# A change to a kernel

A Trainium2 kernel in raw Bass. Each change is traced through the code before it is run; then its result is given, and at the end why.

## The inputs

From the reference program:

~~~python
D_MODEL = 1024
BATCH = 1
SEQ = 256
DEPTH = 2
HEAD_DIM = 64
NSA_HEADS = 8
NSA_KV_HEADS = 2
NSA_GROUP = NSA_HEADS // NSA_KV_HEADS
MOBA_HEADS = 8
MIX_WIDTH = (NSA_HEADS + MOBA_HEADS) * HEAD_DIM
ROT_DIM = HEAD_DIM // 4
ROPE_THETA = 500000.0
CMP_LEN = 32
CMP_STRIDE = 16
CMP_HIDDEN = 256
SLC_BLOCK = 64
SLC_TOPN = 16
WINDOW = 512
MOBA_BLOCK = 256
MOBA_TOPK = 3
Q_BLOCK = 128
SLC_CHUNK = 128
MOBA_CHUNK = 32
D_FF = 2816
EPS = 1e-6
NEG = -1e30
FORCE_BONUS = 1e4
NSA_Q_COLS = NSA_HEADS * HEAD_DIM
NSA_KV_COLS = 3 * 2 * NSA_KV_HEADS * HEAD_DIM
NSA_GATE_COLS = NSA_HEADS * 3
MOBA_COLS = 3 * MOBA_HEADS * HEAD_DIM
IN_COLS = NSA_Q_COLS + NSA_KV_COLS + NSA_GATE_COLS + MOBA_COLS
A_HEADS = 8
IDX_HEADS = 4
IDX_DIM = 64
TOPK_MAX = 256
B_HEADS = 4
B_VDIM = 2 * HEAD_DIM
D_A = A_HEADS * HEAD_DIM
D_B = B_HEADS * B_VDIM
FFN_HIDDEN = -(-8 * D_MODEL // (3 * 256)) * 256
ROPE_THETA_2 = 10000.0
DENSE_Q_BLOCK = 128
SPARSE_Q_BLOCK = 32
POS_OFFSET_MAX = 4096
def setup_inputs(seed=0):
    out = dict(first_inputs(seed))
    for name, value in second_inputs(seed + 1).items():
        if name != "x":
            out[name + "_2"] = value
    return out
def setup_inputs(seed=0):
    import zlib
    import numpy as np
    out = dict(_drawn_inputs(seed))
    spreads = {}
    factors = {'pos_ck': 4.485,
     'norm_ffn2': 2.704,
     'a_q_norm_2': 8.0,
     'a_k_norm_2': 8.0,
     'idx_k_norm_2': 3.909,
     'b_q_norm_2': 6.398,
     'b_k_norm_2': 6.788,
     'b_subln_2': 3.718,
     'ffn_norm_2': 2.725}
    for name, (base, spread) in spreads.items():
        noise = np.random.default_rng([zlib.crc32(name.encode()), seed]).standard_normal(out[name].shape)
        drawn = base * np.exp(spread * noise) if base else spread * noise
        out[name] = __import__('jax').numpy.asarray(drawn.astype(out[name].dtype))
    for name, factor in factors.items():
        out[name] = (out[name] * factor).astype(out[name].dtype)
    return out
~~~

## The kernel

This version passes the check below. Parts that the changes do not touch are left out, as marked.

~~~python
import math
from contextlib import ExitStack
import concourse.bass as bass
from concourse import mybir
import numpy as np
ALU = mybir.AluOpType
ACT = mybir.ActivationFunctionType
AX = mybir.AxisListType
F32 = mybir.dt.float32
F32R = mybir.dt.float32r
I32 = mybir.dt.int32
P = 128
SEQ = 256
TT_ = SEQ // P
DM = 1024
KC = DM // P
# ... lines 17 to 19 left out
DEPTH = 2
# ... lines 21 to 24 left out
SLOTS = 4
UNIT = 2048
# ... lines 27 to 32 left out
U_UP, U_DOWN, U_OUT = 2 * FT, FT, 4
P1_FFN1 = 0
P1_WIN = P1_FFN1 + U_UP + U_DOWN
# ... lines 36 to 44 left out
GAIN_FFN1, GAIN_MIX, GAIN_FFN2, GAIN_ATTN, GAIN_FFN, GAIN_FINAL = (2 * KC * k for k in range(6))
PAIRS1, PAIRS2 = 12, 8
TJ1, TJ2 = 11, 10
STAGES1, STAGES2 = 12, 14
# ... lines 49 to 55 left out
    def index(self, p, it=0):
        return it * SLOTS + (self.base + p)
    def loads(self, p, it=0):
        return (it + ((self.base + p) // SLOTS + 1)) * 32
    def used(self, p, it=0):
        return self.index(p, it) + 1 + SLOTS
    def freed(self, p, it=0):
# ... lines 63 to 67 left out
def build(nc, I, out):
    L = DEPTH
    with ExitStack() as ctx:
        def sb(name, shape, dt=F32):
            return ctx.enter_context(nc.sbuf_tensor(name, shape, dt))
        def sem(name):
            return ctx.enter_context(nc.semaphore(name))
        raw = sb("raw", [P, SLOTS, UNIT])
        w_hi = sb("w_hi", [P, SLOTS, UNIT], F32R)
        w_lo = sb("w_lo", [P, SLOTS, UNIT], F32R)
# ... lines 78 to 103 left out
        region_end = sb("region_end", [P, 13800])
        att = sb("att", [P, 2304])
        ident = sb("ident", [P, P])
        causal = sb("causal", [P, 384])
# ... lines 108 to 114 stand in the diff
        rot1 = sb("rot1", [P, 2, 16])
        neg_max = sb("neg_max", [P, 4, 2])
        sums = sb("sums", [P, 4, 2])
# ... lines 118 to 134 left out
        cmp_max = sb("cmp_max", [P, 16])
        pos_i = sb("pos_i", [P, 2], I32)
        pos_f = sb("pos_f", [P, 2])
        inv_f = sb("inv_f", [P, 32])
# ... lines 139 to 144 stand in the diff
        m8 = sb("m8", [P, 2, 8])
        twice1 = tt1[:, 10:14, :].rearrange("p a n -> p (a n)").rearrange("p (i k e d) -> p i k e d", i=2, k=4, e=2)
        squares2 = proj2[:, 0, GATES2:GATES2 + DM]
        rot_tmp = [proj2[:, 0, GATES2 + DM + 512 * k:GATES2 + DM + 512 * k + 512] for k in range(2)]
# ... lines 149 to 156 left out
        flat = att[:, 992:992 + 960].rearrange("p (k c g n) -> p k c g n", k=2, c=16, g=2)
        ps = ctx.enter_context(nc.psum_tensor("ps", [P, 8, 512], F32))
        loaded = [sem(f"loaded{s}") for s in range(SLOTS)]
        units_hi = sem("units_hi")
# ... lines 161 to 166 stand in the diff
        params2_loaded = sem("params2_loaded")
        bias_loaded = sem("bias_loaded")
# ... lines 169 to 174 stand in the diff
        squares = sem("squares")
        mean_sq = sem("mean_sq")
        roots = sem("roots")
# ... lines 178 to 230 left out
        rope_arg = sem("rope_arg")
        rope_sin = sem("rope_sin")
# ... lines 233 to 281 left out
        PARTS = ((0, 0), (0, 1), (1, 0), (1, 1))
        BANK1 = ((0, 1), (2, 3), (0, 1), (2, 3), (0, 1), (0, 1))
        STAGE_BANKS = (4, 5, 6, 7)
# ... lines 285 to 300 left out
        def _(sp):
            def load(st, p, pieces, it=0):
                sp.wait_ge(units_split, st.freed(p, it))
                assert len(pieces) == 2
                for dst, src in pieces:
                    sp.dma_start(dst, src).then_inc(loaded[st.slot(p)], 16)
            def rows_of(w, l, r0, n, c0, m):
                return w[bass.ds(l, 1), r0:r0 + n * P, c0:c0 + m].rearrange("a (c p) m -> p (a c) m", p=P)
            def slot4(st, p):
# ... lines 310 to 316 stand in the diff
                        load(st, p, [
                            (slot4(st, p)[:, :, 256 * k:256 * k + 256],
# ... lines 319 to 326 stand in the diff
                for u in range(U_DOWN):
                    wide(st, l, p0 + U_UP + u, wd, 256 * u)
            def wide(st, l, p, w, r0):
                load(st, p, [(slot2(st, p)[:, c:c + 1, :], rows_of(w, l, r0 + P * c, 1, 0, DM)) for c in range(2)])
            def win_loads(st, l, p0, w, tiles):
                for n, (c0, m) in enumerate(tiles):
                    for j in range(2):
# ... lines 334 to 356 stand in the diff
                sp.dma_start(pos_rows[16:32, :], I["pos_cv"][bass.ds(l, 1)].rearrange("a (c j) d -> (a c) (j d)", j=2))\
                    .then_inc(params1_loaded, 16)
                for d in range(2):
# ... lines 360 to 381 left out
            for l in range(L):
                st = stream2(l)
                sp.wait_ge(c_evac, 2 * L + 1)
                sp.wait_ge(par_free, l + 1)
                at = 0
                for name, m in (("a_q_norm_2", 64), ("a_k_norm_2", 64), ("idx_k_norm_2", 64), ("b_q_norm_2", 64),
# ... lines 388 to 391 left out
                    sp.dma_start(par2[:, at:at + m], src.broadcast_to([P, m])).then_inc(params2_loaded, 16)
                    at += m
                win_loads(st, l, P2_WIN, I["w_in_2"], WIN2[:2])
                sp.wait_ge(squares, l * 2 + 7)
                sp.dma_start(proj2[:, 1, GATES2:GATES2 + 2 * DM],
                             I["gate_bias_2"][bass.ds(l, 1)].broadcast_to([P, 2 * DM])).then_inc(bias_loaded, 16)
# ... lines 398 to 405 left out
            for i in range(2):
                sp.wait_ge(x_ready, 2 * (7 + 2 * L) + i + 1)
                sp.dma_start(out[0, P * i:P * i + P, :], x[:, i, :]).then_inc(x_stored, 16)
            sp.wait_ge(x_stored, 32)
        @block.gpsimd
        def _(pool):
# ... lines 412 to 421 left out
            select(causal[:, 0:P], [[-1, P]], 0, -NEG, ALU.is_ge)
            select(causal[:, 2 * P:3 * P], [[-1, P]], 0, -NEG, ALU.is_ge)
            select(cmask[:, :, :], [[P, 2], [-16, 16]], -31, NEG, ALU.is_ge)
# ... lines 425 to 430 stand in the diff
                    pool.wait_ge(proj_dve, l * len(WIN1) + n)
                def rotate(c0, n):
                    a = proj1[:, :, c0:c0 + n * DH].rearrange("p i (h d) -> p i h d", d=DH)
# ... lines 434 to 445 left out
                pool.sem_inc(wait_over, 1)
# ... lines 447 to 450 left out
                pool.sem_inc(twice_ready, 1)
# ... lines 452 to 454 left out
                pool.sem_inc(rot_ready, 1)
                projected(3)
                rotate(1024, 2)
                pool.sem_inc(rot_ready, 1)
                projected(4)
                rotate(1304, 8)
                pool.sem_inc(rot_ready, 1)
                projected(5)
                rotate(1816, 8)
                pool.sem_inc(rot_ready, 1)
            for l in range(L):
                def rotate2(c0, n, tabs, scale=None):
# ... lines 467 to 472 left out
                    if scale is not None:
                        pool.wait_ge(head_sq, scale[1])
# ... lines 475 to 480 left out
                    if scale is not None:
                        pool.wait_ge(head_scale, scale[1])
# ... lines 483 to 486 left out
                pool.wait_ge(rope_sin, 2)
# ... lines 488 to 494 left out
                for q, (n, c0, m0, g) in enumerate(HEAD_NORMS):
# ... lines 496 to 504 left out
                    pool.sem_inc(rot_ready, 1)
# ... lines 506 to 510 left out
                pool.sem_inc(yb_sq, 1)
# ... lines 512 to 518 left out
                pool.sem_inc(yb_ready, 1)
                pool.sem_inc(par_free, 1)
        @block.scalar
        def _(act):
            def split(st, p, it=0, m=None, c=4):
                s = st.slot(p)
                act.wait_ge(loaded[s], st.loads(p, it))
                act.wait_ge(units_used, st.freed(p, it))
                src, dst = raw[:, s, :], w_hi[:, s, :]
                if m is not None:
                    src, dst = (a.rearrange("p (c n) -> p c n", c=c)[:, :, 0:m] for a in (src, dst))
                nc.scalar.activation(dst, src, ACT.Copy).then_inc(units_hi, 1)
            def square(X, i, dump=xn, col=0):
                act.wait_ge(x_ready, X * 2 + (i + 1))
                nc.scalar.activation(dump[:, i, :], x[:, i, :], ACT.Square, accum_out=ss[:, col + i:col + i + 1])
            def squared():
                nc.scalar.drain()
                act.sem_inc(squares, 1)
            def root(N, m=2):
                act.wait_ge(mean_sq, N + 1)
                nc.scalar.activation(rstd[:, 0:m], ss[:, 0:m], ACT.Sqrt).then_inc(roots, 1)
                act.wait_ge(rstd_ready, N + 1)
            def turned_in(st, S, gain, X, p, banks=STAGE_BANKS):
                stage(S, gain, PARTS[:2], banks=banks)
                square(X, 0)
                split(st, p + 2)
                stage(S, gain, PARTS[2:], first=2, banks=banks)
                square(X, 1)
                squared()
                split(st, p + 3)
            def stage(S, gain=None, parts=PARTS, first=0, banks=STAGE_BANKS):
                for n, (i, g) in enumerate(parts, first):
                    act.wait_ge(stage_T, S + (n + 1))
                    bank = ps[:, banks[2 * i + g], :].rearrange("p (c t) -> p c t", c=4)
                    tok = slice(P * i, P * i + P)
                    if gain is None:
                        o = nc.scalar.activation(aT_hi[:, 4 * g:4 * g + 4, tok], bank, ACT.Copy)
                    else:
                        for c in range(4):
# ... lines 558 to 564 stand in the diff
                    else:
                        for j in range(2):
                            split(st, pt + 2 + j, it)
                    act.wait_ge(units_used, st.used(pt + 1, it))
                    b = pt // 2 - p0 // 2
                    for i in range(2):
                        o = nc.scalar.activation(sil[:, b % 2, i], ps[:, 2 * (b % 2) + i, 0:256], ACT.Silu,
                                                 scale=rstd[:, i:i + 1])
                    o.then_inc(silu_done, 1)
                    if not first:
                        keep(t - 1, b + 1)
                def keep(t, b):
                    act.wait_ge(g_T, F * FT + t + 1)
                    nc.scalar.activation(gT_hi[:, bass.ds(t * 2, 2), :],
                                         ps[:, 4 + b % 2, :].rearrange("p (c n) -> p c n", c=2), ACT.Copy)\
                        .then_inc(gT_hi_done, 1)
                for t in range(3):
                    tile(t, p0 + 2 * t, first=(t == 0))
                with act.Fori(0, 4) as it:
                    tile(it * 2 + 3, p0 + 6, it)
                    tile(it * 2 + 4, p0 + 8, it)
# ... lines 586 to 610 stand in the diff
                    c0, m = WIN1[n]
                    act.wait_ge(tile_half, l * 6 + (n + 1))
                    dst, src = proj1[:, 0, c0:c0 + m], ps[:, BANK1[n][0], 0:m]
                    if n == 1:
                        dst, src = paired(dst), src.rearrange("p (g r d) -> p g r d", g=2, d=DH)
                    nc.scalar.activation(dst, src, ACT.Copy, scale=rstd[:, 0:1]).then_inc(proj_act, 1)
                def item(k):
                    tj(T, k, tt1[:, ITEM1[k]:ITEM1[k] + 2, :], TBANK1[k], -1.0 if k in NEGATED1 else 1.0)
                def exps(k):
                    for e in range(2):
# ... lines 621 to 626 left out
                        act.sem_inc(pair_exp, 1)
                def probs_turned(k):
# ... lines 629 to 631 left out
                    nc.scalar.activation(pair_pT[k % 2][:, 0, :], ps[:, 6, 0:384], ACT.Copy).then_inc(pair_T_act, 1)
                def out_hi(n, bank, c0, m):
                    nc.scalar.activation(aT_hi[:, n:n + m // SEQ, :], ps[:, bank, c0:c0 + m]
                                         .rearrange("p (c t) -> p c t", t=SEQ), ACT.Copy).then_inc(outT_hi, 1)
# ... lines 636 to 684 left out
                nc.scalar.activation(flat_cex, flat_csc, ACT.Exp, scale=DH ** -0.5).then_inc(c_exp, 1)
# ... lines 686 to 691 left out
                nc.scalar.activation(pcT[:, 0:P], ps[:, 6, 384:512], ACT.Copy).then_inc(cT_ready_act, 1)
# ... lines 693 to 715 left out
            for l in range(L):
                st = stream2(l)
                B = l * STAGES2 + STAGES1 * L
                N, W, T = l * 2 + 6, l * 11, l * TJ2 + TJ1 * L
                J, O = l * PAIRS2 + PAIRS1 * L, l * 2 + 4 * L
                if l == 0:
# ... lines 722 to 736 left out
                    for i in range(2):
                        nc.scalar.activation(x[:, i, :], xn[:, i, :], ACT.Copy, scale=rstd[:, 2 + i:3 + i])\
                            .then_inc(x_ready, 1)
# ... lines 740 to 744 left out
                def evac(n):
                    c0, m = WIN2[n]
                    act.wait_ge(tile_half, l * 11 + (12 + n + 1))
                    nc.scalar.activation(proj2[:, 0, c0:c0 + m], ps[:, BANK2[n][0], 0:m], ACT.Copy,
                                         scale=rstd[:, 0:1]).then_inc(proj_act, 1)
                    act.wait_ge(units_used, st.used(P2_WIN + 2 * n + 1))
                    nc.scalar.activation(proj2[:, 1, c0:c0 + m], ps[:, BANK2[n][1], 0:m], ACT.Copy,
                                         scale=rstd[:, 1:2]).then_inc(tile_done, 1)
                def head_squares(q):
# ... lines 754 to 758 left out
                    else:
# ... lines 760 to 763 left out
                        act.sem_inc(head_sq, 1)
# ... lines 765 to 895 left out
        def _(dve):
            V = nc.vector
            def split(st, p, it=0, m=None, c=4):
                s = st.slot(p)
                dve.wait_ge(units_hi, st.index(p, it) + 1)
                a, h, o = raw[:, s, :], w_hi[:, s, :].bitcast(F32), w_lo[:, s, :]
                if m is not None:
                    a, h, o = (v.rearrange("p (c n) -> p c n", c=c)[:, :, 0:m] for v in (a, h, o))
                V.tensor_tensor(o, a, h, ALU.subtract).then_inc(units_split, 1)
            def norm(N):
                dve.wait_ge(squares, N + 1)
                V.tensor_scalar(ss[:, 0:2], ss[:, 0:2], 1.0 / DM, EPS, ALU.mult, ALU.add).then_inc(mean_sq, 1)
                dve.wait_ge(roots, N + 1)
                V.reciprocal(rstd[:, 0:2], rstd[:, 0:2]).then_inc(rstd_ready, 1)
                V.drain()
            def two_norms(N):
                dve.wait_ge(squares, N + 1)
# ... lines 913 to 915 left out
                V.scalar_tensor_tensor(ss[:, 0:2], ss[:, 2:4], EPS, ss[:, 0:2], ALU.mult, ALU.add).then_inc(mean_sq, 1)
                dve.wait_ge(roots, N + 1)
                V.reciprocal(rstd[:, 0:4], rstd[:, 0:4]).then_inc(rstd_ready, 1)
                V.drain()
            def stage(S, gain=None, parts=PARTS, first=0, banks=STAGE_BANKS):
                for n, (i, g) in enumerate(parts, first):
                    dve.wait_ge(stage_hi, S + (n + 1))
                    bank = ps[:, banks[2 * i + g], :].rearrange("p (c t) -> p c t", c=4)
                    tok = slice(P * i, P * i + P)
                    hi = aT_hi[:, 4 * g:4 * g + 4, tok].bitcast(F32)
                    if gain is None:
                        o = V.tensor_tensor(aT_lo[:, 4 * g:4 * g + 4, tok], bank, hi, ALU.subtract)
                    else:
                        for c in range(4):
                            o = V.scalar_tensor_tensor(aT_lo[:, 4 * g + c, tok], bank[:, c],
                                                       gain_cols[:, gain + 4 * g + c:gain + 4 * g + c + 1], hi[:, c],
                                                       ALU.mult, ALU.subtract)
                    o.then_inc(stage_ready, 1)
            def residual(st, R, p_last, scale, S=None, gain=None, src=((0, 1), (2, 3)), banks=STAGE_BANKS,
                         final=False):
                for i in range(2):
                    if i == 0:
                        dve.wait_ge(down_done, R + 1)
# ... lines 939 to 943 left out
                    o.then_inc(x_ready, 1)
# ... lines 945 to 948 left out
                    if i == 0 and S is not None:
                        stage(S, gain, PARTS[:2], banks=banks)
            def turned_in(st, S, gain, p, banks=STAGE_BANKS):
# ... lines 952 to 958 stand in the diff
                    else:
                        for j in range(2):
                            split(st, pt + 2 + j, it)
                    b = pt // 2 - p0 // 2
                    dve.wait_ge(silu_done, F * FT + t + 1)
                    for i in range(2):
                        o = V.scalar_tensor_tensor(gg[:, b % 2, i], ps[:, 2 * (b % 2) + i, 256:512],
                                                   rstd[:, i:i + 1], sil[:, b % 2, i], ALU.mult, ALU.mult)
                    o.then_inc(g_ready, 1)
                    if not first:
                        keep(t - 1, b + 1)
                def keep(t, b):
                    dve.wait_ge(gT_hi_done, F * FT + t + 1)
                    V.tensor_tensor(gT_lo[:, bass.ds(t * 2, 2), :],
                                    ps[:, 4 + b % 2, :].rearrange("p (c n) -> p c n", c=2),
                                    gT_hi[:, bass.ds(t * 2, 2), :].bitcast(F32), ALU.subtract).then_inc(gT_ready, 1)
                for t in range(3):
                    tile(t, p0 + 2 * t, first=(t == 0))
                with dve.Fori(0, 4) as it:
                    tile(it * 2 + 3, p0 + 6, it)
                    tile(it * 2 + 4, p0 + 8, it)
# ... lines 980 to 985 stand in the diff
            def tj(T, k, dst, bank, sign=1.0):
                dve.wait_ge(tj_done, T + k + 1)
                V.tensor_scalar(dst, ps[:, bank, 0:dst.shape[1] * SEQ].rearrange("p (c n) -> p c n", n=SEQ),
                                sign, None, ALU.mult).then_inc(tj_dve, 1)
            dve.sem_inc(units_split, SLOTS)
            dve.sem_inc(par_free, 1)
            dve.sem_inc(c_evac, 1)
            C1 = 6.28125
# ... lines 994 to 1043 stand in the diff
                T, J, O = l * TJ1, l * PAIRS1, l * 4
                def evac(n):
                    c0, m = WIN1[n]
                    dve.wait_ge(units_used, st.used(win1_unit(n) + 1))
# ... lines 1048 to 1066 left out
                def masked(k):
# ... lines 1068 to 1070 left out
                    dve.sem_inc(wait_over, 1)
# ... lines 1072 to 1096 left out
                def out_lo(part, n, bank, c0, m):
                    dve.wait_ge(outT_hi, O + (part + 1))
                    V.tensor_tensor(aT_lo[:, n:n + m // SEQ, :], ps[:, bank, c0:c0 + m]
                                    .rearrange("p (c t) -> p c t", t=SEQ),
                                    aT_hi[:, n:n + m // SEQ, :].bitcast(F32), ALU.subtract).then_inc(outT_ready, 1)
# ... lines 1102 to 1113 left out
                dve.sem_inc(flat_ready, 1)
# ... lines 1115 to 1128 left out
                dve.sem_inc(wait_over, 1)
# ... lines 1130 to 1165 left out
                V.tensor_tensor(vc_heads[:, :, :, :].rearrange("p m g d -> p (m g) d"), heads(ps[:, 7, 416:480], 8),
                                lanes(head_mask[:, :], DH), ALU.mult).then_inc(kv_c_ready, 1)
                dve.sem_inc(c_evac, 2)
# ... lines 1169 to 1178 left out
                V.tensor_tensor(flat_csc, flat_csc, lanes(cmp_max[:, :], 16), ALU.subtract).then_inc(cs_shifted, 1)
# ... lines 1180 to 1231 left out
                ffn(st, l * 2 + 1, l * 3 + 2, l * 3 + 2, P1_FFN2, [(after, 0, 0, m), (after, 1, 0, m)],
                    S=(l + 1) * STAGES1, gain=GAIN_FFN1 + (l + 1) * KC if l + 1 < L else GAIN_ATTN,
                    final=l + 1 == L)
            for l in range(L):
                st = stream2(l)
                B = l * STAGES2 + STAGES1 * L
                N = l * 2 + 6
# ... lines 1239 to 1254 left out
                W, T = l * 11, l * TJ2 + TJ1 * L
# ... lines 1256 to 1310 left out
                def probs(k):
# ... lines 1312 to 1314 left out
                    for i, (c, n) in enumerate(((0, P), (P, 2 * P))):
                        p0, p1 = (pair_p[:, k % 2, e, c:c + n] for e in range(2))
# ... lines 1317 to 1322 left out
                    if k < 4:
                        V.drain()
                        for i, (c, n) in enumerate(((0, P), (P, 2 * P))):
                            p0, p1 = (pair_p[:, k % 2, e, c:c + n] for e in range(2))
# ... lines 1327 to 1333 left out
                def sparse_lo(h):
                    dve.wait_ge(outT_hi, O + (h + 1))
                    V.tensor_tensor(ya_lo[:, 2 * h:2 * h + 2, :], ps[:, 2 + h, :].rearrange("p (c t) -> p c t", t=SEQ),
                                    ya_hi[:, 2 * h:2 * h + 2, :].bitcast(F32), ALU.subtract).then_inc(outT_ready, 1)
# ... lines 1338 to 1417 left out
                dve.wait_ge(rot_ready, l * 5 + (4 * L + 5))
# ... lines 1419 to 1435 left out
                V.tensor_scalar(ms[:, 0:8], ms[:, 0:8], 1.0 / P, EPS, ALU.mult, ALU.add).then_inc(yb_ms, 1)
# ... lines 1437 to 1468 left out
                if l == 0:
                    dve.wait_ge(x_ready, 2 * 8)
# ... lines 1471 to 1474 left out
                ffn(st, l + 4, l * 2 + 7, l * 2 + 7, P2_FFN, [] if last else [(after, 0, 0, m), (after, 1, 0, m)],
                    scale=1.0, S=None if last else B + STAGES2, gain=None if last else GAIN_ATTN + (l + 1) * KC)
        @block.tensor
        def _(pe):
# ... lines 1479 to 1483 left out
            def split_ready(st, p, it=0):
                pe.wait_ge(units_split, st.index(p, it) + (1 + SLOTS))
# ... lines 1486 to 1490 left out
            def stage(src, ready, n, i, banks=STAGE_BANKS):
                pe.wait_ge(ready, n * 2 + (i + 1))
                turned(src, i, 0, banks)
                turned(src, i, 1, banks)
            def second_half(src, ready, n, banks=STAGE_BANKS):
                return lambda j, k: stage(src, ready, n, 1, banks) if (j, k) == (0, 2) else None
# ... lines 1497 to 1503 stand in the diff
                    if S is not None:
# ... lines 1505 to 1510 stand in the diff
                        if i == 1 and c == 3:
                            o.then_inc(units_used, 1)
                        if half is not None and (j, i, c) == (1, 0, 3):
# ... lines 1514 to 1531 left out
            def wide_pair(st, p, src_hi, src_lo, k0, ready, late):
                for i in range(2):
                    for d in range(2):
# ... lines 1535 to 1537 left out
                        for n in range(2):
                            for c in range(2):
# ... lines 1540 to 1543 left out
                                o = three(ps[:, 2 * i + n, :], src_hi[:, k, P * i:P * i + P],
                                          src_lo[:, k, P * i:P * i + P], w_hi[:, st.slot(p + d), w:w + 512],
                                          w_lo[:, st.slot(p + d), w:w + 512], False, d == 1 and c == 1)
                        if i == 1:
# ... lines 1548 to 1554 stand in the diff
                        pe.wait_ge(g_ready, F * FT + t - 1)
                    full_k(st, S if stat == 0 else None, pt, it, (2 * (b % 2), 2 * (b % 2) + 1), 512,
                           second_half(x, x_ready, X, banks) if stat == 0 else None)
                def turn(t, b, stat=None):
                    pe.wait_ge(g_ready, F * FT + t + 1)
                    if stat is None or stat >= 2:
                        pe.wait_ge(gT_ready, F * FT + t - 1)
                    for c in range(2):
                        for i in range(2):
                            o = nc.tensor.transpose(ps[:, 4 + b % 2, SEQ * c + P * i:SEQ * c + P * i + P],
                                                    gg[:, b % 2, i, P * c:P * c + P], ident[:, :])
                    o.then_inc(g_T, 1)
                def both(t, pt, it=0, stat=None):
                    tile(t, pt, it, stat)
                    b = pt // 2 - p0 // 2
                    if stat is None or stat >= 1:
                        turn(t - 1, b + 1, None if stat is None else stat - 1)
                for t in range(3):
                    both(t, p0 + 2 * t, 0, t)
# ... lines 1574 to 1579 stand in the diff
                         between=(lambda: turn(FT - 1, FT - 1)) if u == 0 else None)
                wide_pair(st, p0 + U_UP + U_DOWN - 2, gT_hi, gT_lo, 2 * (U_DOWN - 2),
                          lambda i, d: pe.wait_ge(gT_ready, F * FT + (U_DOWN - 1 + d)) if i == 0 else None,
                          (lambda: stage(x, x_ready, nxt, 0)) if nxt is not None else None)
            def tjobs(T, ks, jobs, src, tbank=lambda k: 4 + k % 4):
                for k in ks:
                    for e, c0 in enumerate(jobs[k]):
                        for i in range(2):
# ... lines 1588 to 1592 left out
                                block_in = src[:, i, c0:c0 + P]
                            o = nc.tensor.transpose(ps[:, tbank(k), SEQ * e + P * i:SEQ * e + P * i + P],
                                                    block_in, ident[:, :])
# ... lines 1596 to 1608 stand in the diff
                    pe.wait_ge(proj_dve, W + n)
                def turn(ks):
                    tjobs(T, ks, TJOBS1, proj1, lambda k: TBANK1[k])
# ... lines 1612 to 1631 left out
                def pair_pv(k):
# ... lines 1633 to 1635 left out
                    first = k in (0, 4, 8, 10)
# ... lines 1637 to 1645 left out
                def beside_kv(j, k):
                    if (j, k) == (0, 2):
                        stage(x, x_ready, l * 3 + 1, 1)
                        pe.wait_ge(params1_loaded, (l + 1) * 80)
                        pe.sem_inc(wait_over, 1)
                        nc.tensor.transpose(ps[:, 3, 0:32], pos_rows[:, :], ident[0:32, 0:32]).then_inc(pos_T, 1)
# ... lines 1652 to 1704 left out
                def beside_mk(j, k):
# ... lines 1706 to 1712 left out
                    if at == 6:
                        pe.wait_ge(pair_T_act, J + 5)
                        pe.sem_inc(wait_over, 1)
# ... lines 1716 to 1845 left out
            for l in range(L):
                st = stream2(l)
                T, W, A, D = l * TJ2 + TJ1 * L, l * 11, l * 5 + 10, l * 5 + 12
                B, J, O = l * STAGES2 + STAGES1 * L, l * PAIRS2 + PAIRS1 * L, l * 2 + 4 * L
# ... lines 1850 to 1856 left out
                def turn(ks):
# ... lines 1858 to 2000 left out
                first = second_half(x, x_ready, 6 if l == 0 else l * 2 + 7)
# ... lines 2002 to 2067 left out
def shape_constants():
    f = np.float32
    inv1 = np.power(f(500000.0), -(np.arange(0, 16, 2, dtype=f) / f(16))).astype(f)
    ang = np.arange(SEQ, dtype=f)[:, None] * inv1[None, :]
# ... lines 2072 to 2090 left out
~~~

## The check

Each version is built for the chip and then run in the instruction-level simulator with its race detector on. The run must end, and the outputs must be finite and agree with the reference within bounds. A version can fail by a data race, a semaphore race, a deadlock, NaN or inf, wrong values, a read of memory that it has not written, or a refusal by the build. The simulator fills memory that was never written with NaN and refuses most reads of bytes that still belong to an earlier tile.

## Change 1, to the kernel above

~~~diff
--- before.py
+++ after.py
@@ -108,7 +108,8 @@
         cmask = sb("cmask", [P, 2, 16])
         cvalid = sb("cvalid", [P, 2, 16])
         head_mask = sb("head_mask", [P, 8])
-        gain_rows = sb("gain_rows", [88, P])
+        first_rows = sb("first_rows", [2 * KC, P])
+        gain_rows = sb("gain_rows", [88 - 2 * KC, P])
         gain_cols = sb("gain_cols", [P, 88])
         ss = sb("ss", [P, 4])
         rstd = sb("rstd", [P, 4])
@@ -139,6 +140,7 @@
         cs2 = sb("cs2", [P, 2, 2, 32])
         rg = sb("rg", [P, 5, 4, 2, 32])
         row_gain = rg[:, :, :, :, :].rearrange("p a b c d -> p (a b c d)")[:, 0:DM]
+        rope_tmp = rg[:, :, :, :, :].rearrange("p a b c d -> p (a b c d)")[:, DM:DM + 256]
         ms = sb("ms", [P, 66])
         lam = sb("lam", [P, 3])
         iw = sb("iw", [P, 2, 4])
@@ -161,6 +163,8 @@
         units_split = sem("units_split")
         units_used = sem("units_used")
         rope_loaded = sem("rope_loaded")
+        x_loaded = sem("x_loaded")
+        first_gains_loaded = sem("first_gains_loaded")
         setup_loaded = sem("setup_loaded")
         final_gain_loaded = sem("final_gain_loaded")
         params1_loaded = sem("params1_loaded")
@@ -169,6 +173,8 @@
         x_stored = sem("x_stored")
         consts_ready = sem("consts_ready")
         gains_T = sem("gains_T")
+        half_hi = sem("half_hi")
+        half_split = sem("half_split")
         gains_ready = sem("gains_ready")
         x_ready = sem("x_ready")
         final_scaled = sem("final_scaled")
@@ -310,7 +316,7 @@
                 return raw[:, st.slot(p), :].rearrange("p (c n) -> p c n", c=4)
             def slot2(st, p):
                 return raw[:, st.slot(p), :].rearrange("p (c n) -> p c n", c=2)
-            def ffn_loads(st, l, p0, wg, up_off, wu, wd):
+            def ffn_loads(st, l, p0, wg, up_off, wu, wd, first=False):
                 def tile(t, pt, it=0):
                     for j in range(2):
                         p = pt + j
@@ -319,8 +325,10 @@
                              w[bass.ds(l, 1), 512 * j:512 * j + 512, bass.ds(t * 256 + off, 256)]
                              .rearrange("a (c p) m -> p (a c) m", p=P))
                             for k, (w, off) in enumerate(((wg, 0), (wu, up_off)))], it)
-                for t in range(3):
+                for t in range(1 if first else 0, 3):
                     tile(t, p0 + 2 * t)
+                    if first and t == 1:
+                        setup_loads()
                 with sp.Fori(0, 4) as it:
                     tile(it * 2 + 3, p0 + 6, it)
                     tile(it * 2 + 4, p0 + 8, it)
@@ -334,23 +342,34 @@
                         p = p0 + 2 * n + j
                         load(st, p, [(slot4(st, p)[:, 2 * h:2 * h + 2, 0:m],
                                       rows_of(w, l, 512 * j + 256 * h, 2, c0, m)) for h in (1, 0)])
-            sp.dma_start(inv_f[:, :], I["inv_freq2"].broadcast_to([P, 32])).then_inc(rope_loaded, 16)
-            sp.dma_start(pos_i[:, :], I["positions_2"].rearrange("a (i p) -> p (a i)", p=P),
-                         allow_slow_non_contiguous=True).then_inc(rope_loaded, 16)
-            for i in range(2):
-                sp.dma_start(x[:, i, :], I["x"][0, P * i:P * i + P, :]).then_inc(setup_loaded, 16)
-            at = 0
-            for name in ("norm_ffn1", "norm_mix", "norm_ffn2", "attn_norm_2", "ffn_norm_2"):
-                sp.dma_start(gain_rows[at:at + L * KC, :], I[name].rearrange("l (c p) -> (l c) p", p=P))\
+            def ffn1_unit(j):
+                p = P1_FFN1 + j
+                for k, w in enumerate((I["w_ffn1_gate"], I["w_ffn1_up"])):
+                    sp.dma_start(raw[:, j, :].rearrange("p (c n) -> p c n", c=4)[:, :, 256 * k:256 * k + 256],
+                                 w[0:1, 512 * j:512 * j + 512, 0:256].rearrange("a (c p) m -> p (a c) m", p=P))\
+                        .then_inc(loaded[j], 16)
+            sp.dma_start(x[:, 0, :], I["x"][0, 0:P, :]).then_inc(x_loaded, 16)
+            sp.dma_start(first_rows[:, :], I["norm_ffn1"].rearrange("l (c p) -> (l c) p", p=P))\
+                .then_inc(first_gains_loaded, 16)
+            ffn1_unit(0)
+            ffn1_unit(1)
+            sp.dma_start(x[:, 1, :], I["x"][0, P:2 * P, :]).then_inc(x_loaded, 16)
+            def setup_loads():
+                at = 0
+                for name in ("norm_mix", "norm_ffn2", "attn_norm_2", "ffn_norm_2"):
+                    sp.dma_start(gain_rows[at:at + L * KC, :], I[name].rearrange("l (c p) -> (l c) p", p=P))\
+                        .then_inc(setup_loaded, 16)
+                    at += L * KC
+                sp.dma_start(gain_rows[at:at + KC, :], I["norm_final"].rearrange("(c p) -> c p", p=P))\
                     .then_inc(setup_loaded, 16)
-                at += L * KC
-            sp.dma_start(gain_rows[at:at + KC, :], I["norm_final"].rearrange("(c p) -> c p", p=P))\
-                .then_inc(setup_loaded, 16)
-            sp.dma_start(head_mask[:, :], I["head_mask"]).then_inc(setup_loaded, 16)
-            sp.dma_start(rot1[:, :, :], I["rot1"].rearrange("(i p) n -> p i n", p=P)).then_inc(setup_loaded, 16)
+                sp.dma_start(head_mask[:, :], I["head_mask"]).then_inc(setup_loaded, 16)
+                sp.dma_start(rot1[:, :, :], I["rot1"].rearrange("(i p) n -> p i n", p=P)).then_inc(setup_loaded, 16)
+                sp.dma_start(inv_f[:, :], I["inv_freq2"].broadcast_to([P, 32])).then_inc(rope_loaded, 16)
+                sp.dma_start(pos_i[:, :], I["positions_2"].rearrange("a (i p) -> p (a i)", p=P),
+                             allow_slow_non_contiguous=True).then_inc(rope_loaded, 16)
             for l in range(L):
                 st = stream1(l)
-                ffn_loads(st, l, P1_FFN1, I["w_ffn1_gate"], 0, I["w_ffn1_up"], I["w_ffn1_down"])
+                ffn_loads(st, l, P1_FFN1, I["w_ffn1_gate"], 0, I["w_ffn1_up"], I["w_ffn1_down"], l == 0)
                 sp.wait_ge(c_evac, l * 2 + 1)
                 sp.dma_start(pos_rows[0:16, :], I["pos_ck"][bass.ds(l, 1)].rearrange("a (c j) d -> (a c) (j d)", j=2))\
                     .then_inc(params1_loaded, 16)
@@ -425,6 +444,7 @@
             select(cvalid[:, :, :], [[P, 2], [-16, 16]], -31, 0.0, ALU.is_ge)
             nc.gpsimd.drain()
             pool.sem_inc(consts_ready, 1)
+            pool.wait_ge(setup_loaded, 16 * 7)
             for l in range(L):
                 def projected(n):
                     pool.wait_ge(proj_act, l * len(WIN1) + n)
@@ -558,7 +578,7 @@
                             o = nc.scalar.activation(aT_hi[:, 4 * g + c, tok], bank[:, c], ACT.Copy,
                                                      scale=gain_cols[:, gain + 4 * g + c:gain + 4 * g + c + 1])
                     o.then_inc(stage_hi, 1)
-            def ffn(st, F, N, p0, nxt):
+            def ffn(st, F, N, p0, nxt, aside=None):
                 def tile(t, pt, it=0, first=False):
                     if first:
                         root(N)
@@ -586,25 +606,43 @@
                 keep(FT - 1, FT - 1)
                 for u in range(U_DOWN - 2):
                     split(st, p0 + U_UP + 2 + u)
+                    if u == 4 and aside is not None:
+                        aside()
                 for args in nxt:
                     split(*args)
             def tj(T, k, dst, bank, sign=1.0):
                 act.wait_ge(tj_done, T + k + 1)
                 nc.scalar.activation(dst, ps[:, bank, 0:dst.shape[1] * SEQ]
                                      .rearrange("p (c n) -> p c n", n=SEQ), ACT.Copy, scale=sign).then_inc(tj_act, 1)
-            for n in range(2):
-                act.wait_ge(rope_arg, n + 1)
-                nc.scalar.activation(cs2[:, n, :, :], att[:, 64 * n:64 * n + 64].rearrange("p (i f) -> p i f", i=2),
-                                     ACT.Sin).then_inc(rope_sin, 1)
+            def rope():
+                for n in range(2):
+                    act.wait_ge(rope_arg, n + 1)
+                    nc.scalar.activation(cs2[:, n, :, :], rope_tmp[:, 64 * n:64 * n + 64].rearrange("p (i f) -> p i f", i=2),
+                                         ACT.Sin).then_inc(rope_sin, 1)
+            def first_unit():
+                act.wait_ge(loaded[0], 32)
+                for h, signal in enumerate((half_hi, units_hi)):
+                    nc.scalar.activation(w_hi[:, 0, 1024 * h:1024 * h + 1024], raw[:, 0, 1024 * h:1024 * h + 1024], ACT.Copy)\
+                        .then_inc(signal, 1)
             for l in range(L):
                 st = stream1(l)
                 after = stream1(l + 1) if l + 1 < L else stream2(0)
                 if l == 0:
-                    split(st, 0)
                     act.wait_ge(gains_ready, 1)
+                    stage(0, GAIN_FFN1, PARTS[:1])
+                    first_unit()
+                    stage(0, GAIN_FFN1, PARTS[1:2], first=1)
                     split(st, 1)
-                turned_in(st, l * STAGES1, GAIN_FFN1 + l * KC, l * 3, P1_FFN1)
-                ffn(st, l * 2, l * 3, P1_FFN1, [(st, P1_WIN), (st, P1_WIN + 1)])
+                    square(0, 0)
+                    split(st, 2)
+                    stage(0, GAIN_FFN1, PARTS[2:], first=2)
+                    square(0, 1)
+                    squared()
+                    split(st, 3)
+                else:
+                    turned_in(st, l * STAGES1, GAIN_FFN1 + l * KC, l * 3, P1_FFN1)
+                ffn(st, l * 2, l * 3, P1_FFN1, [(st, P1_WIN), (st, P1_WIN + 1)], rope if l == 0 else None)
+                act.wait_ge(gains_ready, 2)
                 turned_in(st, l * STAGES1 + 4, GAIN_MIX + l * KC, l * 3 + 1, P1_WIN)
                 T, J, O = l * TJ1, l * PAIRS1, l * 4
                 def evac(n):
@@ -952,7 +990,7 @@
                 split(st, p + 2)
                 stage(S, gain, PARTS[2:], first=2, banks=banks)
                 split(st, p + 3)
-            def ffn(st, F, R, N, p0, nxt, scale=0.5, S=None, gain=None, final=False):
+            def ffn(st, F, R, N, p0, nxt, scale=0.5, S=None, gain=None, final=False, aside=None):
                 def tile(t, pt, it=0, first=False):
                     if first:
                         norm(N)
@@ -980,6 +1018,8 @@
                 keep(FT - 1, FT - 1)
                 for u in range(U_DOWN - 2):
                     split(st, p0 + U_UP + 2 + u)
+                    if u == 2 and aside is not None:
+                        aside()
                 for args in nxt:
                     split(*args)
                 residual(st, R, p0 + U_UP + U_DOWN - 1, scale, S, gain, final=final)
@@ -994,50 +1034,65 @@
             C2 = float(np.float32(np.round((2 * math.pi - C1) * 2.0 ** 19) / 2.0 ** 19))
             C3 = float(np.float32(2 * math.pi - C1 - C2))
             MAGIC = 12582912.0
-            dve.wait_ge(rope_loaded, 32)
-            V.tensor_copy(pos_f[:, :], pos_i[:, :])
+            def rope():
+                dve.wait_ge(rope_loaded, 32)
+                V.tensor_copy(pos_f[:, :], pos_i[:, :])
+                V.drain()
+                ang = rope_tmp[:, 128:192].rearrange("p (i f) -> p i f", i=2)
+                turns = rope_tmp[:, 192:256]
+                for i in range(2):
+                    V.tensor_scalar(ang[:, i, :], inv_f[:, :], pos_f[:, i:i + 1], None, ALU.mult)
+                V.drain()
+                for n, (turn, shift) in enumerate(((0.25, math.pi / 2), (0.0, 0.0))):
+                    r = rope_tmp[:, 64 * n:64 * n + 64]
+                    V.tensor_scalar(turns, rope_tmp[:, 128:192], 1.0 / (2 * math.pi), turn, ALU.mult, ALU.add)
+                    V.drain()
+                    V.tensor_scalar(turns, turns, MAGIC, None, ALU.add)
+                    V.drain()
+                    V.tensor_scalar(turns, turns, MAGIC, None, ALU.subtract)
+                    V.drain()
+                    V.scalar_tensor_tensor(r, turns, -C1, rope_tmp[:, 128:192], ALU.mult, ALU.add)
+                    V.drain()
+                    V.scalar_tensor_tensor(r, turns, -C2, r, ALU.mult, ALU.add)
+                    V.drain()
+                    V.scalar_tensor_tensor(r, turns, -C3, r, ALU.mult, ALU.add)
+                    V.drain()
+                    V.tensor_scalar(r, r, shift, 3.1415925, ALU.add, ALU.min)
+                    V.drain()
+                    V.tensor_scalar(r, r, -3.1415925, None, ALU.max).then_inc(rope_arg, 1)
+            def other_gains():
+                dve.wait_ge(setup_loaded, 16 * 7)
+                dve.wait_ge(gains_T, 2)
+                V.tensor_copy(gain_cols[:, 2 * KC:88], ps[:, 6, 0:88 - 2 * KC])
+                V.drain()
+                V.tensor_tensor(gain_cols[:, GAIN_ATTN:GAIN_ATTN + KC], gain_cols[:, GAIN_ATTN:GAIN_ATTN + KC],
+                                gain_cols[:, GAIN_FINAL:GAIN_FINAL + KC], ALU.mult).then_inc(gains_ready, 1)
+                V.drain()
+                rope()
+            def first_unit():
+                for h, (ready, signal) in enumerate(((half_hi, half_split), (units_hi, units_split))):
+                    dve.wait_ge(ready, 1)
+                    part = slice(1024 * h, 1024 * h + 1024)
+                    V.tensor_tensor(w_lo[:, 0, part], raw[:, 0, part], w_hi[:, 0, part].bitcast(F32), ALU.subtract)\
+                        .then_inc(signal, 1)
+            dve.wait_ge(x_loaded, 16)
+            dve.sem_inc(x_ready, 1)
+            dve.wait_ge(gains_T, 1)
+            V.tensor_copy(gain_cols[:, 0:2 * KC], ps[:, 0, 0:2 * KC]).then_inc(gains_ready, 1)
             V.drain()
-            ang = att[:, 128:192].rearrange("p (i f) -> p i f", i=2)
-            turns = att[:, 192:256]
-            for i in range(2):
-                V.tensor_scalar(ang[:, i, :], inv_f[:, :], pos_f[:, i:i + 1], None, ALU.mult)
-            V.drain()
-            for n, (turn, shift) in enumerate(((0.25, math.pi / 2), (0.0, 0.0))):
-                r = att[:, 64 * n:64 * n + 64]
-                V.tensor_scalar(turns, att[:, 128:192], 1.0 / (2 * math.pi), turn, ALU.mult, ALU.add)
-                V.drain()
-                V.tensor_scalar(turns, turns, MAGIC, None, ALU.add)
-                V.drain()
-                V.tensor_scalar(turns, turns, MAGIC, None, ALU.subtract)
-                V.drain()
-                V.scalar_tensor_tensor(r, turns, -C1, att[:, 128:192], ALU.mult, ALU.add)
-                V.drain()
-                V.scalar_tensor_tensor(r, turns, -C2, r, ALU.mult, ALU.add)
-                V.drain()
-                V.scalar_tensor_tensor(r, turns, -C3, r, ALU.mult, ALU.add)
-                V.drain()
-                V.tensor_scalar(r, r, shift, 3.1415925, ALU.add, ALU.min)
-                V.drain()
-                V.tensor_scalar(r, r, -3.1415925, None, ALU.max).then_inc(rope_arg, 1)
-            dve.wait_ge(rope_sin, 2)
-            dve.wait_ge(setup_loaded, 16 * 10)
-            dve.wait_ge(gains_T, 1)
-            V.tensor_copy(gain_cols[:, :], ps[:, 0, 0:88])
-            V.drain()
-            V.tensor_tensor(gain_cols[:, GAIN_ATTN:GAIN_ATTN + KC], gain_cols[:, GAIN_ATTN:GAIN_ATTN + KC],
-                            gain_cols[:, GAIN_FINAL:GAIN_FINAL + KC], ALU.mult).then_inc(gains_ready, 1)
-            V.drain()
-            dve.sem_inc(x_ready, 2)
             for l in range(L):
                 st = stream1(l)
                 after = stream1(l + 1) if l + 1 < L else stream2(0)
                 if l == 0:
-                    split(st, 0)
+                    stage(0, GAIN_FFN1, PARTS[:1])
+                    first_unit()
+                    stage(0, GAIN_FFN1, PARTS[1:2], first=1)
+                    dve.wait_ge(x_loaded, 32)
+                    dve.sem_inc(x_ready, 1)
                     split(st, 1)
-                    stage(0, GAIN_FFN1, PARTS[:2])
                 turned_in(st, l * STAGES1, GAIN_FFN1 + l * KC, P1_FFN1)
                 ffn(st, l * 2, l * 3, l * 3, P1_FFN1, [(st, P1_WIN), (st, P1_WIN + 1)],
-                    S=l * STAGES1 + 4, gain=GAIN_MIX + l * KC)
+                    S=l * STAGES1 + 4, gain=GAIN_MIX + l * KC, aside=other_gains if l == 0 else None)
                 turned_in(st, l * STAGES1 + 4, GAIN_MIX + l * KC, P1_WIN)
                 for t in (kflat_hi, kflat_lo, vflat_hi, vflat_lo):
                     V.memset(t[:, 480:578].bitcast(F32), 0.0)
@@ -1497,7 +1552,9 @@
             def full_k(st, S, pt, it, banks, m, beside=None, before=None, half=None):
                 for j, i in ((0, 0), (0, 1), (1, 0), (1, 1)) if S is None else ((0, 0), (1, 0), (0, 1), (1, 1)):
                     p = pt + j
-                    if i == 0:
+                    if i == 0 and (S, j) == (0, 0):
+                        pe.wait_ge(half_split, 1)
+                    elif i == 0:
                         split_ready(st, p, it)
                     if before is not None and j == 0:
                         before(i)
@@ -1505,6 +1562,8 @@
                         pe.wait_ge(stage_ready, S + (1 + 2 * i + j))
                     for c in range(4):
                         k = 4 * j + c
+                        if S == 0 and (j, i, c) == (0, 0, 2):
+                            split_ready(st, p, it)
                         o = three(ps[:, banks[i], 0:m], aT_hi[:, k, P * i:P * i + P], aT_lo[:, k, P * i:P * i + P],
                                   w_hi[:, st.slot(p), 512 * c:512 * c + m], w_lo[:, st.slot(p), 512 * c:512 * c + m],
                                   k == 0, k == KC - 1)
@@ -1548,7 +1607,7 @@
                             o.then_inc(units_used, 1)
                         elif d == 1:
                             o.then_inc(down_done, 1)
-            def ffn(st, F, S, p0, X, nxt=None, banks=STAGE_BANKS):
+            def ffn(st, F, S, p0, X, nxt=None, banks=STAGE_BANKS, aside=None):
                 def tile(t, pt, it=0, stat=None):
                     b = pt // 2 - p0 // 2
                     if stat is None or stat >= 2:
@@ -1574,6 +1633,8 @@
                 with pe.Fori(0, 4) as it:
                     both(it * 2 + 3, p0 + 6, it)
                     both(it * 2 + 4, p0 + 8, it)
+                if aside is not None:
+                    aside()
                 for u in range(U_DOWN - 2):
                     pe.wait_ge(gT_ready, F * FT + u + 1)
                     wide(st, p0 + U_UP + u, u, gT_hi, gT_lo, 2 * u, order=(1, 0) if u == 0 else (0, 1),
@@ -1596,13 +1657,17 @@
                     o.then_inc(tj_done, 1)
             pe.sem_inc(units_used, SLOTS)
             pe.wait_ge(consts_ready, 1)
-            pe.wait_ge(setup_loaded, 16 * 10)
-            nc.tensor.transpose(ps[:, 0, 0:88], gain_rows[:, :], ident[0:88, 0:88]).then_inc(gains_T, 1)
+            pe.wait_ge(first_gains_loaded, 16)
+            nc.tensor.transpose(ps[:, 0, 0:2 * KC], first_rows[:, :], ident[0:2 * KC, 0:2 * KC]).then_inc(gains_T, 1)
             for l in range(L):
                 st = stream1(l)
                 if l == 0:
                     stage(x, x_ready, 0, 0)
-                ffn(st, l * 2, l * STAGES1, P1_FFN1, l * 3, l * 3 + 1)
+                def other_gains():
+                    pe.wait_ge(setup_loaded, 16 * 7)
+                    nc.tensor.transpose(ps[:, 6, 0:88 - 2 * KC], gain_rows[:, :], ident[0:88 - 2 * KC, 0:88 - 2 * KC])\
+                        .then_inc(gains_T, 1)
+                ffn(st, l * 2, l * STAGES1, P1_FFN1, l * 3, l * 3 + 1, aside=other_gains if l == 0 else None)
                 T, J, O, W = l * TJ1, l * PAIRS1, l * 4, l * 6
                 def projected(n):
                     pe.wait_ge(proj_act, W + n)
~~~

### Trace

1. Inventory in diff order.
- Buffers: `first_rows` [16, 128] is split off, `gain_rows` shrinks to 72 rows, and `rope_tmp` aliases `rg` columns 1024..1279.
- Semaphores: `x_loaded`, `first_gains_loaded`, `half_hi` and `half_split` are added.
- SP: `ffn_loads` gets `first`. x half 0, first gains, units 0 and 1, then x half 1 are issued up front. Everything else moves into `setup_loads`.
- Pool: a wait on `setup_loaded` of 112 is added.
- ACT: `ffn` gets `aside`, rope moves there, `first_unit` splits slot 0 in halves, and there is a wait on `gains_ready` of 2.
- DVE: rope and the other gains move to an aside. The start now waits on `x_loaded` at 16, later at 32.
- PE: `half_split` is used in `full_k`, a 16-row transpose goes to bank 0, and a 72-row transpose goes to bank 6.

2. Shapes. Four names give 4 * 16 = 64 rows plus 8 for `norm_final`, which is 72 = 88 - 16. `GAIN_MIX` is 16, so columns 16..87 match `gain_cols[:, 2 * KC:88]`, and `norm_ffn1` takes 0..15. `rg` holds 5*4*2*32 = 1280 floats per partition, so `DM:DM + 256` ends exactly at 1280. SBUF grows by 512 bytes a partition. The total cannot be formed because other buffers are left out.

3. Setup count. The DMAs on `setup_loaded` are 4 + 1 + 1 + 1 = 7, total 112. All three waiters (pool, DVE, PE) ask `16 * 7`, the complete total, so no partial mix can satisfy them. `rope_loaded` has two DMAs and one wait at 32, also the total. `first_gains_loaded` has one DMA and a wait at 16. These three are sound.

4. `loaded[0]` and `loaded[1]`. `ffn1_unit(j)` issues two DMAs of 16 onto `loaded[j]`. ACT waits `act.wait_ge(loaded[0], 32)` in `first_unit`, and `split(st, 1)` asks `loads(1)` = 32 if the base of stream1(0) is 0, as the hard-coded slot index assumes. The loop `range(1 if first else 0, 3)` skips only t = 0, so t = 1 loads units 2 and 3, and t = 2 reuses slots 0 and 1 after `freed`. Again the whole total is awaited.

5. `x_loaded`. Writers: `sp.dma_start(x[:, 0, :], I["x"][0, 0:P, :]).then_inc(x_loaded, 16)` and later `sp.dma_start(x[:, 1, :], ...).then_inc(x_loaded, 16)`. Between them SP issues the first gains and four weight DMAs, with no wait among them. Waiter: `dve.wait_ge(x_loaded, 16)`, then `dve.sem_inc(x_ready, 1)`. Which DMA can supply those 16? The semaphore can reach 32, and each DMA posts its 16 increments from up to 16 engines independently. The value 16 can therefore come from half 1 alone, or from a mixture such as 13 of half 0 and 3 of half 1.

6. Does issue order close it? The Trainium skill on DMA says that completion is not FIFO per issuing engine, that nothing orders DMAs across the 16 engines, and that two in-flight DMAs sharing one semaphore let the earlier wait pass before its data has landed; it asks for one semaphore per in-flight slot. Both halves span 128 partitions, so both are spread over 16 engines. The intervening five DMAs make the overlap less likely in time but do not hold back issue of half 1. No SP wait stands between, so nothing makes the second increment follow the DVE's wait.

7. Consequence. After the wait, `x_ready` becomes 1, PE runs `stage(x, x_ready, 0, 0)` on `x[:, 0, :]`, and ACT later squares it. Under a mixed count those reads are unordered with half 0's DMA writes. The ambiguous wait is at the root of that. The old text put both x DMAs on `setup_loaded` and waited for the complete `16 * 10`, so the hazard is new. The second wait, `dve.wait_ge(x_loaded, 32)`, is the total and is sound.

8. First-unit counts. ACT increments `half_hi`, then `units_hi` once. DVE waits each at 1, then increments `half_split` and `units_split`, the latter to 5. PE waits `half_split` at 1 for c = 0 and 1, and `split_ready` at c = 2 asks 0 + 1 + 4 = 5. Columns 0..1023 cover c = 0 and 1 at 512 each, so the halves agree. Later `full_k` calls have S of None or at least 4, so the special case does not recur.

9. Could the prologue deadlock? ACT waits `gains_ready` 1, and DVE gives it after `gains_T` 1, which PE gives after `first_gains_loaded`. ACT then does stage 0, `first_unit`, stage 1, `split(st, 1)`; DVE follows with stage 0, `first_unit`, stage 1, `x_loaded` 32, split 1, and `turned_in` from split 2. Squares of half 1 need `x_ready` 2, raised by DVE before its split 1. The order is consistent and no cycle appears.

10. Bank 0 and bank 6. DVE's copy out of bank 0 precedes `gains_ready`, hence ACT's stage, `stage_ready` and PE's first matmul into bank 0. For bank 6, PE's aside comes after the Fori loop; the earlier `stage` reads ended before the `stage_ready` waits in `full_k`. `turn` uses banks 4 and 5. The next write to bank 6 is the second-half stage, which needs `x_ready` from DVE's residual, after DVE's aside in queue order. Ordered.

11. Aside order. DVE runs its aside at u == 2 and needs only `gains_T` 2 and loads. PE gives the former before its down units. ACT reaches rope at u == 4, after DVE can have raised `rope_arg`. `gains_ready` 2 precedes ACT's next gain use. The pool still has `pool.wait_ge(rope_sin, 2)` before its second-program work, so the removed DVE wait on `rope_sin` leaves that cover; `att` is no longer the scratch. Other users of `rg` are partly left out and carry no weight here.

12. Weighing. The counts, banks and aliases traced hold on the printed lines. The one open place is the partial wait at 16 on a semaphore two in-flight DMAs both raise. It is met at the very start, on the first x data, before any other new mechanism, and a detector that asks whether different increments can meet a wait should report it regardless of timing. The data race on `x[:, 0, :]` is its consequence, so a semaphore race is forecast. The remaining doubt is whether the detector treats DMAs of one issuing queue as ordered.

Verdict before the run: it fails with a semaphore race (chance of passing: 14 in 100).

### Result

The version failed with a semaphore race.

~~~text
SemaphoreRace: DVE (I-3719) waits for semaphore $108 x_loaded >= 16, which can be met by SP (I-52) (incremented it to 16) and also by SP (I-58) (incremented it to 32): on hardware the wait may pass after either.
~~~

## Trying a fix

Steps 5 to 7 found this fault: in the message I-52 is the SP load of `x[:, 0, :]`, I-58 that of `x[:, 1, :]`, and I-3719 the DVE's `x_loaded` wait for 16. Half 1 needs its own semaphore, which leaves both loads free to overlap; steps 3 and 4 cleared the other shared counts.

~~~diff
--- before.py
+++ after.py
@@ -165,4 +165,5 @@
         rope_loaded = sem("rope_loaded")
         x_loaded = sem("x_loaded")
+        x1_loaded = sem("x1_loaded")
         first_gains_loaded = sem("first_gains_loaded")
         setup_loaded = sem("setup_loaded")
@@ -354,5 +355,5 @@
             ffn1_unit(0)
             ffn1_unit(1)
-            sp.dma_start(x[:, 1, :], I["x"][0, P:2 * P, :]).then_inc(x_loaded, 16)
+            sp.dma_start(x[:, 1, :], I["x"][0, P:2 * P, :]).then_inc(x1_loaded, 16)
             def setup_loads():
                 at = 0
@@ -1088,5 +1089,5 @@
                     first_unit()
                     stage(0, GAIN_FFN1, PARTS[1:2], first=1)
-                    dve.wait_ge(x_loaded, 32)
+                    dve.wait_ge(x1_loaded, 16)
                     dve.sem_inc(x_ready, 1)
                     split(st, 1)
~~~

Each semaphore now has one DMA and one wait for its full 16, so neither load can meet the other's wait, and `x_ready` rises to 1 and 2 in the DVE's order. The patch costs one semaphore. The main risk is a second fault, hidden so far, in left-out uses of `rg`, `cs2` or the moved setup. The printed orderings look closed, so passing is likely. Chance of passing: 83 in 100.

The patched version passed the check.

The run confirms that with `x1_loaded` the check finds no race and the values agree; the patched version was not run on a chip. The patch cures the fault: each x load has its own semaphore and each DVE wait asks for that load's full 16. It adds no wait between the two loads and gives up only one more semaphore. No other printed wait needs the same mending.

## Why change 1 failed

The deciding rule is the message's: a wait must not be one that different increments can meet. The Trainium skill's DMA page gives the reason, as step 6 says, and also records stale reads on trn2 when two DMAs in flight shared a semaphore, so the values can be wrong on a chip; no run of this kernel on a chip is shown here. Before the change, both x DMAs stood on `setup_loaded`, under a wait for the complete `16 * 10`.

The trace in hindsight. The forecast was right. Steps 5 and 6 decided it, and both hold: the partial wait at 16, two writers, and no SP wait between them. Step 12's doubt, whether the detector orders DMAs of one issuing queue, is settled for this pair: both increments come from SP and the wait was still refused. Step 4 rested on an assumed base of 0 for the first stream, and step 11 left other users of `rg` open because their lines are left out; the pass of the patched version shows no fault there in the simulator. No second fault appeared.

To carry over. When loads are split so that work can start after the first one, check each DMA wait against the full total of its semaphore: a wait below that total, with a later DMA already free to increment the same semaphore, can be met by the wrong load. Give each load a semaphore of its own, wait for the total, or hold the later DMA back until the earlier one has completed; the first of these keeps both the early start and the overlap of the loads.
